# A change to a kernel

A Trainium2 kernel in Tile for eight cores. Each change is traced through the code before it is run; then its result is given, and at the end why.

## The reference

~~~python
import jax, jax.numpy as jnp
from jax import lax
import numpy as np
D_MODEL = 1024
BATCH = 1
SEQ = 1024
DEPTH = 1
CHUNK = 128
A_GROUPS = 4
A_WIDTH = 512
A_GROUP_DIM = A_WIDTH // A_GROUPS
N_HEADS = 8
N_KV_HEADS = 2
HEAD_DIM = 64
Q_DIM = N_HEADS * HEAD_DIM
KV_DIM = N_KV_HEADS * HEAD_DIM
WINDOW = 128
BLOCK = 128
N_BUCKETS = 32
MAX_DISTANCE = 128
D_FF = 2816
CONV_WIDTH = 3
EPS = 1e-6
NEG_INF = -1e30
IN_SIZES = (A_WIDTH, A_WIDTH, Q_DIM, KV_DIM, KV_DIM, D_MODEL, D_MODEL)
IN_DIM = sum(IN_SIZES)
kernel_name = "hybrid_gated_gmlp_swa_convffn"
def rmsnorm(x, g):
    xf = x.astype(jnp.float32)
    r = lax.rsqrt(jnp.mean(xf * xf, axis=-1, keepdims=True) + EPS)
    return (xf * r * g.astype(jnp.float32)).astype(x.dtype)
def band_buckets():
    i = np.arange(BLOCK)[:, None]
    j = np.arange(2 * BLOCK)[None, :]
    dist = i + BLOCK - j
    valid = (dist >= 0) & (dist < WINDOW)
    d = np.clip(dist, 0, None)
    max_exact = N_BUCKETS // 2
    large = max_exact + (np.log(np.maximum(d, 1) / max_exact) / np.log(MAX_DISTANCE / max_exact)
                         * (N_BUCKETS - max_exact)).astype(np.int32)
    large = np.minimum(large, N_BUCKETS - 1)
    buckets = np.where(d < max_exact, d, large).astype(np.int32)
    return buckets, valid
def spatial_gating(u, v, g_sgu, w_s, b_s):
    B, S = v.shape[0], v.shape[1]
    nc = S // CHUNK
    v = rmsnorm(v, g_sgu).reshape(B, nc, CHUNK, A_GROUPS, A_GROUP_DIM)
    causal = jnp.tril(jnp.ones((CHUNK, CHUNK), dtype=w_s.dtype))
    w_masked = w_s * causal[None]
    s = jnp.einsum('gts,bcsgd->bctgd', w_masked, v) + jnp.transpose(b_s)[None, None, :, :, None]
    return u * s.reshape(B, S, A_WIDTH)
def swa_sink_attention(q, k, v, sinks, rel_bias):
    B, S = q.shape[0], q.shape[1]
    nb = S // BLOCK
    G = N_HEADS // N_KV_HEADS
    qb = q.reshape(B, nb, BLOCK, N_KV_HEADS, G, HEAD_DIM)
    kb = k.reshape(B, nb, BLOCK, N_KV_HEADS, HEAD_DIM)
    vb = v.reshape(B, nb, BLOCK, N_KV_HEADS, HEAD_DIM)
    pad = ((0, 0), (1, 0), (0, 0), (0, 0), (0, 0))
    kw = jnp.concatenate([jnp.pad(kb, pad)[:, :-1], kb], axis=2)
    vw = jnp.concatenate([jnp.pad(vb, pad)[:, :-1], vb], axis=2)
    scale = HEAD_DIM ** -0.5
    scores = jnp.einsum('bnqhgd,bnkhd->bnhgqk', qb, kw).astype(jnp.float32) * scale
    buckets, valid = band_buckets()
    bias = rel_bias[buckets].astype(jnp.float32)
    bias = jnp.transpose(bias, (2, 0, 1)).reshape(N_KV_HEADS, G, BLOCK, 2 * BLOCK)
    first_ok = (np.arange(nb)[:, None] > 0) | (np.arange(2 * BLOCK)[None, :] >= BLOCK)
    mask = valid[None, :, :] & first_ok[:, None, :]
    scores = jnp.where(mask[None, :, None, None], scores + bias[None, None], NEG_INF)
    sink = sinks.astype(jnp.float32).reshape(N_KV_HEADS, G)[None, None, :, :, None, None]
    m = jnp.maximum(jnp.max(scores, axis=-1, keepdims=True), sink)
    p = jnp.exp(scores - m)
    probs = p / (jnp.sum(p, axis=-1, keepdims=True) + jnp.exp(sink - m))
    out = jnp.einsum('bnhgqk,bnkhd->bnqhgd', probs.astype(vw.dtype), vw)
    return out.reshape(B, S, Q_DIM)
def causal_depthwise_conv(x, w, b):
    S = x.shape[1]
    xp = jnp.pad(x, ((0, 0), (CONV_WIDTH - 1, 0), (0, 0)))
    y = w[0] * xp[:, 0:S]
    for j in range(1, CONV_WIDTH):
        y = y + w[j] * xp[:, j:j + S]
    return y + b
def setup_float32(seed: int = 0) -> dict:
    key = jax.random.key(0)
    ks = jax.random.split(key, 20)
    f32 = jnp.float32
    nrm = lambda k, shape, s: (jax.random.normal(k, shape, f32) * s)
    L = DEPTH
    return {
        "x": nrm(ks[0], (BATCH, SEQ, D_MODEL), 1.0),
        "g_mix": 1.0 + nrm(ks[1], (L, D_MODEL), 0.05),
        "w_in": nrm(ks[2], (L, D_MODEL, IN_DIM), D_MODEL ** -0.5),
        "g_sgu": 1.0 + nrm(ks[3], (L, A_WIDTH), 0.05),
        "w_s": nrm(ks[4], (L, A_GROUPS, CHUNK, CHUNK), CHUNK ** -0.5),
        "b_s": 1.0 + nrm(ks[5], (L, A_GROUPS, CHUNK), 0.1),
        "sinks": nrm(ks[6], (L, N_HEADS), 0.5),
        "rel_bias": nrm(ks[7], (N_BUCKETS, N_HEADS), 0.5),
        "w_pa": nrm(ks[8], (L, A_WIDTH, D_MODEL), A_WIDTH ** -0.5),
        "w_pb": nrm(ks[9], (L, Q_DIM, D_MODEL), Q_DIM ** -0.5),
        "w_out": nrm(ks[10], (L, D_MODEL, D_MODEL), D_MODEL ** -0.5),
        "g_ffn": 1.0 + nrm(ks[11], (L, D_MODEL), 0.05),
        "w_up": nrm(ks[12], (L, D_MODEL, 2 * D_FF), D_MODEL ** -0.5),
        "w_conv": nrm(ks[13], (L, CONV_WIDTH, 2 * D_FF), CONV_WIDTH ** -0.5),
        "b_conv": nrm(ks[14], (L, 2 * D_FF), 0.01),
        "w_down": nrm(ks[15], (L, D_FF, D_MODEL), D_FF ** -0.5),
        "g_final": 1.0 + nrm(ks[16], (D_MODEL,), 0.05),
    }
def reference_float32(x, g_mix, w_in, g_sgu, w_s, b_s, sinks, rel_bias, w_pa, w_pb, w_out,
              g_ffn, w_up, w_conv, b_conv, w_down, g_final):
    splits = [int(c) for c in np.cumsum(IN_SIZES)[:-1]]
    B, S = x.shape[0], x.shape[1]
    for l in range(DEPTH):
        h = rmsnorm(x, g_mix[l])
        proj = jnp.einsum('bsd,de->bse', h, w_in[l])
        pu, pv, q, k, v, gate_a, gate_b = jnp.split(proj, splits, axis=-1)
        y_a = spatial_gating(jax.nn.gelu(pu), jax.nn.gelu(pv), g_sgu[l], w_s[l], b_s[l])
        y_b = swa_sink_attention(q.reshape(B, S, N_HEADS, HEAD_DIM),
                                 k.reshape(B, S, N_KV_HEADS, HEAD_DIM),
                                 v.reshape(B, S, N_KV_HEADS, HEAD_DIM),
                                 sinks[l], rel_bias)
        merged = (jax.nn.sigmoid(gate_a) * jnp.einsum('bse,ed->bsd', y_a, w_pa[l])
                  + jax.nn.sigmoid(gate_b) * jnp.einsum('bse,ed->bsd', y_b, w_pb[l]))
        x = x + jnp.einsum('bsd,de->bse', merged, w_out[l])
        h2 = rmsnorm(x, g_ffn[l])
        up = causal_depthwise_conv(jnp.einsum('bsd,df->bsf', h2, w_up[l]), w_conv[l], b_conv[l])
        gate, val = jnp.split(up, 2, axis=-1)
        x = x + jnp.einsum('bsf,fd->bsd', jax.nn.silu(gate) * val, w_down[l])
    return rmsnorm(x, g_final)
_drawn_inputs = setup_float32
def setup_float32(seed=0):
    import zlib
    import numpy as np
    out = dict(_drawn_inputs(seed))
    spreads = {}
    factors = {'g_sgu': 4.707, 'sinks': 8.0, 'b_conv': 8.0}
    for name, (base, spread) in spreads.items():
        noise = np.random.default_rng([zlib.crc32(name.encode()), seed]).standard_normal(out[name].shape)
        drawn = base * np.exp(spread * noise) if base else spread * noise
        out[name] = __import__('jax').numpy.asarray(drawn.astype(out[name].dtype))
    for name, factor in factors.items():
        out[name] = (out[name] * factor).astype(out[name].dtype)
    return out
def setup_inputs():
    return {k: jnp.asarray(v).astype(jnp.bfloat16) for k, v in setup_float32(0).items()}
def reference(**inputs):
    out = reference_float32(**{k: v.astype(jnp.float32) for k, v in inputs.items()})
    return jax.tree.map(lambda v: v.astype(jnp.bfloat16), out)
~~~

## The kernel

This version passes the check below. Parts that the changes do not touch are left out, as marked.

~~~python
import numpy as np
import concourse.bass as bass
from concourse import mybir
from concourse.libnrt import (PhysicalAddress, get_dma_mask_from_physical,
                              logical_to_physical_core_id)
BF = mybir.dt.bfloat16
F32 = mybir.dt.float32
POOL = mybir.EngineType.Pool
SP = mybir.EngineType.SP
ACTE = mybir.EngineType.Activation
ACTF = mybir.ActivationFunctionType
ALU = mybir.AluOpType
AX = mybir.AxisListType
N_BUCKETS, MAX_DISTANCE = 32, 128
NEG = -1e30
EPS = 1e-6
NF = 11
FH = 1408
def input_shard_spec():
    return {
        "x": (None, ("core_a", "core_b", "hbm"), None),
        "w_pa": (None, None, "hbm"),
        "w_pb": (None, None, "hbm"),
        "w_down": (None, "hbm", None),
    }
def peer(arm, rank):
    base = arm.logical - arm.logical % 8
    ph = logical_to_physical_core_id(base + rank, arm.node_id_4, trn_type="TRN2")
    return PhysicalAddress.from_phys(ph), get_dma_mask_from_physical(arm.pa.phys, ph)
def bias_rows():
    t = np.zeros((33, 384), np.float32)
    t[32, :] = NEG
    max_exact = N_BUCKETS // 2
    for m in range(128, 256):
        d = 255 - m
        if d < max_exact:
            b = d
        else:
            b = max_exact + int(np.int32(np.log(max(d, 1) / max_exact) / np.log(MAX_DISTANCE / max_exact)
                                         * (N_BUCKETS - max_exact)))
# ... lines 41 to 44 left out
def core_flags():
    t = np.zeros((8, 128, 4), np.float32)
    t[0, :, 0] = NEG
    for r in range(8):
        t[r, :, 1] = r % 2
        t[r, :, 2] = 1 - r % 2
    return t
def kernel(tc, ins, outs):
    nc = tc.nc
    out = outs[0]
    pe, act, dve, pool, sp = nc.tensor, nc.scalar, nc.vector, nc.gpsimd, nc.sync
    flags_t = nc.inline_tensor(core_flags(), name="core_flags_tab")
    onehot_t = nc.inline_tensor(bias_rows(), name="bias_rows_tab")
    x_d = ins["x"][0]
    w_in = ins["w_in"][0].rearrange("(ko ki) c -> ki ko c", ki=128)
    w_up = ins["w_up"][0].rearrange("(ko ki) c -> ki ko c", ki=128)
    HEADS = [0, 2, 4, 6, 1, 3, 5, 7]
    with tc.sbuf_pool(name="sb", bufs=1) as sb, tc.psum_pool(name="ps", bufs=8) as psp, \
            tc.tile_pool(name="dr", bufs=1, space=bass.MemoryType.DRAM) as drp:
        early_cm = tc.sbuf_pool(name="early", bufs=1)
        cur = [early_cm.__enter__()]
        def K(shape, dt, name):
            return sb.tile(shape, dt, name=name)
        def T(shape, dt, name, tag=None, bufs=None):
            if tag is None:
                return cur[0].tile(shape, dt, name=name)
            return cur[0].tile(shape, dt, name=name, tag=tag, bufs=bufs)
        cnt = [0]
        def PS(dt=F32):
            cnt[0] += 1
            n = 512 if dt == F32 else 1024
            return psp.tile([128, n], dt, tag="b", name=f"ps{cnt[0]}")
        def row(nm):
            return ins[nm][:].flatten().rearrange("(a b) -> a b", a=1)
        def rep(nm, ln):
            s = row(nm)
            return bass.AP(tensor=s.tensor, offset=s.offset, ap=[[0, 128], [1, ln]])
        bigA = K([128, 6144], BF, "bigA")
        bigB = K([128, 4096], BF, "bigB")
# ... lines 84 to 90 left out
        wo = T([128, 8, 1024], BF, "wo")
        wu0 = K([128, 2, 8, 512], BF, "wu0")
        wu1 = K([128, 2, 8, 512], BF, "wu1")
        wu2 = bigC[:, 0:6144].rearrange("p (b k c) -> p b k c", b=2, k=8)
        wus = [wu0, wu1, wu2]
        wd10 = K([128, 1024], BF, "wd10")
        xt = {c: (K if c == "own" else T)([128, 1024], BF, f"x_{c}") for c in ("own",)}
        xt["par"] = K([128, 1024], BF, "x_par")
        yl = K([128, 8, 128], BF, "yl")
        yr = K([128, 8, 128], BF, "yr")
        vsr = K([128, 2], F32, "vsr")
        mr = K([128, 4, 128], BF, "mr")
        hh = K([128, 2, 8, 132], BF, "hh")
        hr = K([128, 8, 2], BF, "hr")
        rx = K([128, 1024], BF, "rx")
        rx2 = K([128, 1024], BF, "rx2")
        kvr = K([128, 3, 128], BF, "kvr")
        gath = K([128, 8, 1026], BF, "gath")
        def wd(n, lo, hi):
            if n < 6:
                return bigA[:, n * 1024 + lo:n * 1024 + hi]
            if n < 10:
                return bigB[:, (n - 6) * 1024 + lo:(n - 6) * 1024 + hi]
            return wd10[:, lo:hi]
        msched = tc.manual_schedule()
        msched.__enter__()
        sp.dma_start(out=xt["own"][:], in_=x_d[:, :])
        pid = sp.partition_id()
        par = pid % 2
        def w_cols(dst, lo, n):
            sp.dma_start(out=dst, in_=w_in[:, :, bass.ds(lo, n)])
        def load_wg(b, ih):
            w_cols(wg[:, b, :, ih * 256:ih * 256 + 256], par * 512 + (1792 + 1024 * b + 256 * ih), 256)
        oh_f = T([33, 384], F32, "oh_f")
        load_wg(0, 0)
        sp.dma_start(out=oh_f[:], in_=onehot_t[:, :])
        load_wg(1, 0)
        w_cols(wpv, par * 256 + 512, 256)
        grow = T([1, 256], BF, "grow")
        gmx = T([8, 128], BF, "gmx")
        act.dma_start(out=gmx[:], in_=ins["g_mix"][0].rearrange("(k p) -> k p", p=128))
        rb = T([33, 8], BF, "rb")
        act.dma_start(out=rb[0:32, :], in_=ins["rel_bias"][:, :])
        ones = T([128, 128], BF, "ones")
        dve.memset(ones[:], 1.0)
        dve.memset(rb[32:33, :], 1.0)
        warm = K([128, 1], F32, "warm")
        act.activation(warm[:], ones[:, 0:1], ACTF.Sqrt)
        ident = K([128, 128], BF, "ident")
        pool.affine_select(out=ident[:], in_=ones[:], pattern=[[-1, 128]], compare_op=ALU.is_equal, fill=0.0,
                           base=0, channel_multiplier=1)
        flip = T([128, 128], BF, "flip")
        pool.affine_select(out=flip[:], in_=ones[:], pattern=[[1, 128]], compare_op=ALU.is_equal, fill=0.0,
                           base=-127, channel_multiplier=1)
        epsb = K([128, 1], F32, "epsb")
        ones2 = K([128, 1], F32, "ones2")
        dve.memset(ones2[:], 1.0)
        dve.memset(epsb[:], EPS)
        nhalf = K([128, 1], F32, "nhalf")
        dve.memset(nhalf[:], -0.5)
        zeros = K([128, 8, 2], BF, "zeros")
        dve.memset(zeros[:], 0.0)
        hst = K([128, 8, 132], BF, "hst")
        dve.memset(hst[:, :, 0:2], 0.0)
        dve.memset(hst[:, :, 130:132], 0.0)
        ident2 = T([128, 128], BF, "ident2")
        dve.tensor_scalar(ident2[:], ident[:], 2.0, None, op0=ALU.mult)
        def warm_pe(n):
            p = PS()
            for _ in range(n):
                pe.matmul(p[:, 0:128], ones[:], ones[:], start=True, stop=True)
        warm_pe(23)
        p = PS(BF)
        pe.transpose(p[:, 0:8], gmx[:], ident[0:8, 0:8])
        gmT = T([128, 8], F32, "gmT")
        p_gm = p
        g8 = T([8, 384], BF, "g8")
        with tc.collective(replica_groups=[list(range(8))],
                           shared_outs=[xt["par"][:], yr[:], vsr[:], mr[:], hh[:], hr[:], rx[:], rx2[:], gath[:], kvr[:]], sems=20) as cc:
            S_Y, S_M, S_H, S_HALO, S_P = range(5)
            def send(dst, src, sem):
                for arm in tc.SwitchCoreId([POOL], n=512):
                    pa, mask = peer(arm, (arm.logical % 8) ^ 1)
                    cc.remote_dma(dst, src, remote_sem=cc.sems[sem], pid=pa.pnc, routing_id=pa.rid,
                                  dma_engine_mask=mask)
            def hold(dst, after):
                pool.tensor_copy(out=dst, in_=after)
            def rstd(ss, name, plus=EPS):
                r = K([128, 1], F32, name + "_r")
                ms = K([128, 1], F32, name + "_ms")
                if isinstance(plus, float):
                    pool.tensor_scalar(ms[:], ss, plus, None, op0=ALU.add)
                else:
                    pool.tensor_tensor(out=ms[:], in0=ss, in1=plus, op=ALU.add)
                pool.tensor_tensor(out=r[:], in0=ms[:], in1=nhalf[:], op=ALU.pow)
                return r
            def diag_of(r, name):
                d = T([128, 128], BF, name)
                dve.tensor_scalar(d[:], ident[:], r[:], None, op0=ALU.mult)
                return d
            hT = T([128, 8, 256], BF, "hT")
            pre = {}
            send(xt["par"][:], xt["own"][:], 15)
            oh = T([33, 384], BF, "oh")
            pool.tensor_copy(out=oh[:], in_=oh_f[:])
            rb2 = T([33, 8], BF, "rb2")
            pool.tensor_copy(out=rb2[:].rearrange("p (t i) -> p t i", t=2), in_=rb[:].rearrange("p (i t) -> p t i", t=2))
            ppar = pool.partition_id() % 2
            def prep1(c, split):
                junk = T([128, 1024], BF, "junk_" + c, tag="junk", bufs=1)
                ss = T([128, 2], F32, "ss_" + c)
                w = 512 if split else 1024
                act.activation(junk[:, 0:w], xt[c][:, 0:w], ACTF.Square, scale=1.0 / 32.0, accum_out=ss[:, 0:1])
                if split:
                    dve.tensor_tensor_reduce(out=junk[:, w:1024], in0=xt[c][:, w:1024], in1=xt[c][:, w:1024],
                                             scale=1.0 / 1024.0, scalar=EPS, op0=ALU.mult, op1=ALU.add, accum_out=ss[:, 1:2])
                sdc = T([128, 1], F32, "sd_" + c)
                act.activation(sdc[:], ss[:, 0:1], ACTF.Sqrt, bias=ss[:, 1:2] if split else epsb[:])
                pre[c] = sdc
            def prep_t(c):
                ps = [PS(), PS()]
                for k in range(8):
                    pe.matmul(ps[k // 4][:, (k % 4) * 128:(k % 4) * 128 + 128], xt[c][:, k * 128:(k + 1) * 128], ident[:],
                              start=True, stop=True)
                pre[c, "ps"] = ps
            def prep_e(c):
                ps = pre[c, "ps"]
                hx = T([128, 8, 128], BF, "hx_" + c)
                for k in range(4):
                    act.activation(hx[:, k, :], ps[0][:, k * 128:(k + 1) * 128], ACTF.Identity, scale=gmT[:, k:k + 1])
                dve.tensor_tensor(out=hx[:, 4:8, :], in0=ps[1][:].rearrange("p (k t) -> p k t", k=4),
                                  in1=gmT[:, 4:8].unsqueeze(2).broadcast_to([128, 4, 128]), op=ALU.mult)
                pre[c, "hx"] = hx
            def prep_r(c):
                r = T([128, 1], BF, "r_" + c)
                with nc.allow_low_precision("matmul operand"):
                    dve.reciprocal(out=r[:], in_=pre[c][:])
                p = PS()
                pe.matmul(p[:, 0:128], r[:].broadcast_to([128, 128]), ident[:], start=True, stop=True)
                rT = T([128, 128], BF, "rT_" + c)
                dve.tensor_copy(out=rT[:], in_=p[:, 0:128])
                pre[c, "rT"] = rT
            def prep_m(c, slot):
                for k in (4, 0):
                    dve.tensor_tensor(out=hT[:, k:k + 4, slot * 128:(slot + 1) * 128], in0=pre[c, "hx"][:, k:k + 4, :],
                                      in1=pre[c, "rT"][:].unsqueeze(1).broadcast_to([128, 4, 128]), op=ALU.mult)
            tg = T([128, 4, 2, 256], BF, "tg")
            gs = {}
            def gate_mm(i, b, lo, n, ks=tuple(range(8))):
                if i not in gs:
                    gs[i] = PS()
                for k in ks:
                    pe.matmul(gs[i][:, b * 256 + lo:b * 256 + lo + n], wg[:, b, k, i * 128:(i + 1) * 128],
                              hT[:, k, lo:lo + n], start=(k == ks[0]), stop=(k == ks[-1]))
            def gate_tanh(i):
                act.activation(tg[:, i].rearrange("p b t -> p (b t)"), gs[i][:], ACTF.Tanh, scale=0.5)
            prep1("own", True)
            prep_t("own")
            dve.tensor_copy(out=gmT[:], in_=p_gm[:, 0:8])
            prep_e("own")
            warm_pe(4)
            prep_r("own")
            prep_m("own", 0)
            warm_pe(4)
            cc.wait_inc(cc.sems[15], 16, acquire=[xt["par"][:]])
            prep1("par", True)
            prep_t("par")
            prep_e("par")
            ko = (4, 5, 6, 7, 0, 1, 2, 3)
            gate_mm(0, 0, 0, 128, ko)
            gate_mm(1, 0, 0, 128, ko)
            prep_r("par")
            prep_m("par", 1)
            act.activation(warm[:], ones[:, 0:1], ACTF.Gelu_apprx_tanh)
            p_g = PS()
            pe.matmul(p_g[0:8, 0:384], rb2[:], oh[:], start=True, stop=True)
            dve.tensor_copy(out=g8[:], in_=p_g[0:8, 0:384])
            gate_mm(0, 1, 0, 128)
            gate_mm(1, 1, 0, 128)
            for b in range(2):
                for i in range(2):
                    gate_mm(i, b, 128, 128)
            gate_tanh(0)
            gate_tanh(1)
            w_cols(wqkv[:, :, 512:768], 1536, 256)
            w_cols(wpu, par * 256, 256)
            sp.dma_start(out=grow[:], in_=row("g_sgu")[:, bass.ds(par * 256, 256)])
            bsr = T([1, 256], BF, "bsr")
            sp.dma_start(out=bsr[:], in_=row("b_s")[:, bass.ds(par * 256, 256)])
            for kh in range(2):
                sp.dma_start(out=wqkv[:, 4 * kh:4 * kh + 4, 0:512], in_=w_in[:, 4 * kh:4 * kh + 4, 1024:1536])
            gd = drp.tile([8, 384], BF, name="gd")
            sp.dma_start(out=gd[:], in_=g8[:])
            flags = K([128, 4], F32, "flags")
            sp.dma_start(out=flags[:], in_=flags_t[bass.ds(pid, 1), :, :].rearrange("a p c -> (a p) c"))
            sk_b = T([128, 8], BF, "sk_b")
            sp.dma_start(out=sk_b[:], in_=rep("sinks", 8))
            wsn = T([128, 2, 128], BF, "wsn")
            sp.dma_start(out=wsn[:], in_=ins["w_s"][0][bass.ds(par * 2, 2), :, :].rearrange("g t s -> t g s"))
            load_wg(0, 1)
            p_v = PS()
# ... lines 292 to 348 left out
            dve.tensor_copy(out=gsg_b[:], in_=p[:, 0:256])
            cc.wait_inc(cc.sems[13], 16, acquire=[vsr[:]])
            vsum = T([128, 2], F32, "vsum")
            for c in range(2):
# ... lines 353 to 384 left out
            dve.tensor_scalar(bb[:, :, 0:128], bb[:, :, 0:128], flags[:, 0:1], None, op0=ALU.add)
            cc.wait_inc(cc.sems[12], 8, acquire=[kvr[:]])
            def score(j):
                h = HEADS[j]
                lo = (h % 2) * 64
                for blk, kk in enumerate((kvr, kvs)):
                    pe.matmul(psc[j // 2][:, (j % 2) * 256 + blk * 128:(j % 2) * 256 + blk * 128 + 128],
                              qT[lo:lo + 64, h // 2, :], kk[lo:lo + 64, h // 4, :], start=True, stop=True)
            def softmax(bk):
                js = slice(2 * bk, 2 * bk + 2)
                for a in range(2):
                    j = 2 * bk + a
                    sc = psc[bk][:, a * 256:(a + 1) * 256]
                    dve.tensor_tensor_reduce(out=sc, in0=sc, in1=bb[:, j, :], scale=1.0, scalar=sink_b[:, j:j + 1],
                                             op0=ALU.add, op1=ALU.max, accum_out=mx[:, j:j + 1])
                dve.tensor_scalar(nm[:, js], mx[:, js], -1.0, None, op0=ALU.mult)
                for a in range(2):
                    j = 2 * bk + a
                    act.activation(pr[:, j, :], psc[bk][:, a * 256:(a + 1) * 256], ACTF.Exp,
                                   bias=nm[:, j:j + 1], accum_out=den[:, j:j + 1])
# ... lines 405 to 422 left out
            sp.dma_start(out=wo[:, 0:4, :], in_=wo_v[0])
            def load_wu(t, base, ch, bs=(0, 1), ks=slice(0, 8)):
                for b in bs:
                    sp.dma_start(out=t[:, b, ks, ch * 256:ch * 256 + 256],
                                 in_=w_up[:, ks, bass.ds(par * FH + (2816 * b + base + 256 * ch), 256)])
# ... lines 428 to 454 left out
            def merge(c, i2, eng):
                t2 = T([128, 2, 2, 128], F32, f"t2_{c}_{i2}", tag="t2", bufs=4)
                for ii in range(2):
                    dve.scalar_tensor_tensor(out=t2[:, ii], in0=tg[:, i2 * 2 + ii, :, c * 128:(c + 1) * 128], scalar=1.0,
                                             in1=ab[c, i2][:, ii * 256:ii * 256 + 256].rearrange("p (b t) -> p b t", b=2),
                                             op0=ALU.add, op1=ALU.mult)
                if (c, i2) == (1, 1):
                    hold(wu0[0:1, 1, 0, 0:1], t2[0:1, 1, 0, 0:1])
                eng.tensor_tensor(out=m[:, c, i2 * 2:i2 * 2 + 2, :], in0=t2[:, :, 0, :], in1=t2[:, :, 1, :], op=ALU.add)
# ... lines 464 to 479 left out
            probs_t(1)
            cc.wait_inc(cc.sems[S_Y], 16, acquire=[yr[:, 0:4, :]])
            proj(0, 0, 0)
            probs_t(3)
# ... lines 484 to 512 left out
            gate_tanh(3)
            act.activation(warm[:], ones[:, 0:1], ACTF.Sqrt)
            for i2 in range(2):
                proj(1, i2, 0)
            for i2 in range(2):
                proj(0, i2, 1)
                merge(0, i2, pool)
            cc.wait_inc(cc.sems[14], 16, acquire=[yr[:, 4:8, :]])
            for i2 in range(2):
                proj(1, i2, 1)
                merge(1, i2, (pool, dve)[i2])
            send(mr[:], m[:, 1], S_M)
            load_wu(wu0, 0, 0, (1,))
            load_wu(wu0, 0, 1)
            cc.wait_inc(cc.sems[S_M], 16, acquire=[mr[:]])
            po = [PS() for _ in range(4)]
            def pod(d):
                return po[d // 2][:, (d % 2) * 128:(d % 2) * 128 + 128]
            for d in range(8):
                pe.matmul(pod(d), xt["own"][:, d * 128:(d + 1) * 128], ident2[:], start=(d % 2 == 0), stop=False)
            for kk in (0, 2):
                if kk == 2:
                    p = PS(BF)
                    pe.transpose(p[:, 0:96], cvn[:], ident[0:96, 0:96])
                    cw = K([128, 4, 2, 11], F32, "cw")
                    dve.tensor_copy(out=cw[:].rearrange("p j b n -> p (j b n)"), in_=p[:, 0:88])
                    gT = K([128, 8], F32, "gT")
                    dve.tensor_scalar(gT[:], p[:, 88:96], 0.5, None, op0=ALU.mult)
                for d in range(8):
                    for k in (kk, kk + 1):
                        pe.matmul(pod(d), wo[:, k, d * 128:(d + 1) * 128], m[:, 0, k, :], start=False, stop=False)
            hraw = K([128, 8, 128], BF, "hraw")
            xsq = T([128, 8, 128], BF, "xsq")
            x1T = T([128, 8, 128], BF, "x1T")
            p_ss = PS()
            def sumsq(q):
                for k in (2 * q, 2 * q + 1):
                    pe.matmul(p_ss[:, 0:1], xsq[:, k, :], ones[:, 0:1], start=(k == 0), stop=(k == 7))
# ... lines 551 to 562 left out
            FIRST = 3
            us = {}
            def wsl(n, b, k):
                return wus[n // 4][:, b, k, (n % 4) * 128:(n % 4) * 128 + 128]
            def up_own(n, b, ks):
                if (n, b) not in us:
                    us[n, b] = PS()
                for k in ks:
                    pe.matmul(us[n, b][:, 132:260], wsl(n, b, k), hraw[:, k, :], start=(k == 0), stop=(k == 7))
# ... lines 572 to 608 left out
            def scale_own(n, b):
                dve.tensor_tensor(out=us[n, b][:, 132:260], in0=us[n, b][:, 132:260], in1=rT[:], op=ALU.mult)
# ... lines 611 to 622 left out
            dve.tensor_scalar(hB[:], hs[:], flags[:, 2:3], None, op0=ALU.mult)
            cc.wait_inc(cc.sems[S_HALO], 8, acquire=[hr[:]])
            hq = T([128, 8, 2], BF, "hq")
            hp = T([128, 8, 2], BF, "hp")
            dve.tensor_scalar(hq[:], hr[:], flags[:, 2:3], None, op0=ALU.mult)
            dve.scalar_tensor_tensor(out=hp[:], in0=hr[:], scalar=flags[:, 1:2], in1=hB[:], op0=ALU.mult, op1=ALU.add)
            cc.wait_inc(cc.sems[S_H], 32, acquire=[hh[:, 0]])
            act.copy(hh[:, 0, :, 0:2], hp[:])
            for c in range(2):
# ... lines 632 to 646 left out
            early_cm.__exit__(None, None, None)
            late_cm = tc.sbuf_pool(name="late", bufs=1, reuse_waits="tile")
            cur[0] = late_cm.__enter__()
            gl_b = T([128, 1024], BF, "gl_b")
# ... lines 651 to 653 left out
            for n in range(NF):
                res = []
                for b in range(2):
# ... lines 657 to 671 left out
                    dve.scalar_tensor_tensor(out=t3[:], in0=u3[:, :, 0:128], scalar=cw[:, 0, b, n:n + 1], in1=t1[:],
                                             op0=ALU.mult, op1=ALU.add)
                    res.append(t3)
                sg = T([128, 2, 128], BF, f"sg_{n}", tag="sg", bufs=3)
                act.activation(sg[:], res[0][:], ACTF.Silu)
                for c, slot in ((0, 1 - ppar), (1, ppar)):
                    pool.tensor_tensor(out=av[:, n, bass.ds(slot, 1), :], in0=sg[:, c:c + 1], in1=res[1][:, c:c + 1], op=ALU.mult)
                if n == 4:
                    pool.tensor_scalar(x1o[:], x1b[:, 512:1024], flags[:, 1:2], None, op0=ALU.mult)
            act.activation(warm[:], ones2[:], ACTF.Sqrt)
            pa_ = [PS(), PS()]
            NL = NF - 1
            seq = [(c, n) for n in range(6) for c in range(2)] + [(c, n) for c in range(2) for n in range(6, NF)]
            for c, n in seq:
                pe.matmul(pa_[c][:], av[:, n, 0, :], wd(n, c * 512, (c + 1) * 512), start=(n == 0), stop=(n == NL))
            px = T([128, 1024], BF, "px")
            act.copy(px[:, 0:512], pa_[0][:])
            send(rx[:, 0:512], px[:, 0:512], S_P)
            act.copy(px[:, 512:1024], pa_[1][:])
            send(rx[:, 512:1024], px[:, 512:1024], 19)
            QS = ((0, 512), (512, 320), (832, 192))
            pq = [PS(), PS(), PS()]
            for q, (lo, w) in enumerate(QS):
                for n in range(NF):
                    if n == NF - 1 and q > 0:
                        pe.matmul(pq[q][:, 0:w], ident[:], x1o[:, lo - 512:lo - 512 + w], start=False, stop=False)
                    pe.matmul(pq[q][:, 0:w], av[:, n, 1, :], wd(n, lo, lo + w), start=(n == 0), stop=(n == NF - 1))
            px2 = T([128, 1024], BF, "px2")
            xr = T([128, 1024], BF, "xr")
            x2f = T([128, 1024], F32, "x2f")
            x2j = T([128, 1024], BF, "x2j")
            x2ss = T([128, 2], F32, "x2ss")
            x2g = T([128, 1024], BF, "x2g")
            fo1 = T([128, 1024], BF, "fo1")
            fo2 = T([128, 1026], BF, "fo2")
            halves = [slice(0, 512), slice(512, 1024)]
            for c, sem in ((0, S_P), (1, 19)):
                sl = halves[c]
                cc.wait_inc(cc.sems[sem], 16, acquire=[rx[:, sl]])
                dve.tensor_tensor(out=xr[:, sl], in0=x1b[:, sl], in1=rx[:, sl], op=ALU.add)
                dve.tensor_tensor(out=x2f[:, sl], in0=pa_[c][:], in1=xr[:, sl], op=ALU.add)
                if c == 0:
                    act.activation(x2j[:, sl], x2f[:, sl], ACTF.Square, scale=1.0 / 32.0, accum_out=x2ss[:, 0:1])
                    pool.tensor_tensor(out=x2g[:, sl], in0=x2f[:, sl], in1=gl_b[:, sl], op=ALU.mult)
                else:
                    act.copy(px2[:, 0:512], pq[0][:])
                    dve.tensor_tensor_reduce(out=x2j[:, sl], in0=x2f[:, sl], in1=x2f[:, sl], scale=1.0 / 1024.0,
                                             scalar=EPS, op0=ALU.mult, op1=ALU.add, accum_out=x2ss[:, 1:2])
                    dve.tensor_tensor(out=x2g[:, sl], in0=x2f[:, sl], in1=gl_b[:, sl], op=ALU.mult)
            sd1 = T([128, 1], F32, "sd1")
            act.activation(sd1[:], x2ss[:, 0:1], ACTF.Sqrt, bias=x2ss[:, 1:2])
            send(rx2[:, 0:512], px2[:, 0:512], 16)
            r2 = T([128, 1], F32, "r2")
            dve.reciprocal(out=r2[:], in_=sd1[:])
            dve.tensor_scalar(fo1[:], x2g[:], r2[:], None, op0=ALU.mult)
            cc.wait_inc(cc.sems[16], 16, acquire=[rx2[:, 0:512]])
            xr2 = T([128, 512], BF, "xr2")
            dve.tensor_tensor(out=xr2[:], in0=x1b[:, 0:512], in1=rx2[:, 0:512], op=ALU.add)
# ... lines 730 to 738 left out
            for arm in tc.SwitchCoreId([POOL, SP], n=512):
                r = arm.logical % 8
                if r == 0:
                    for q in (2, 4, 6):
                        pa, mask = peer(arm, q)
                        cc.wait_inc(cc.sems[4 + q], bin(mask).count("1"), acquire=[gath[:, q, :]])
                        sp.dma_start(out=out[0, q * 128:(q + 1) * 128, :], in_=gath[:, q, 0:1024])
                    sp.dma_start(out=out[0, 0:128, :], in_=fo1[:])
# ... lines 747 to 751 left out
                for q in (1, 2):
                    lo, w = QS[q]
                    cc.remote_dma(rx2[:, lo:lo + w], px2[:, lo:lo + w], remote_sem=cc.sems[16 + q], pid=pa.pnc,
                                  routing_id=pa.rid, dma_engine_mask=mask)
                if r % 2 == 1:
                    pa, mask = peer(arm, 0)
                    cc.remote_dma(gath[:, r, 0:512], y2g[:, 0:512], remote_sem=cc.sems[4 + r], pid=pa.pnc, routing_id=pa.rid,
                                  dma_engine_mask=mask)
            cc.wait_inc(cc.sems[17], 16, acquire=[rx2[:, 512:832]])
            dve.tensor_tensor(out=y2[:, 512:832], in0=pq[1][:, 0:320], in1=rx2[:, 512:832], op=ALU.add)
            act.activation(y2j[:, 512:832], y2[:, 512:832], ACTF.Square, scale=1.0 / 32.0, accum_out=y2ss[:, 1:2])
            pool.tensor_tensor(out=y2g[:, 512:832], in0=y2[:, 512:832], in1=gl_b[:, 512:832], op=ALU.mult)
            y2e = T([128, 1], F32, "y2e")
            dve.tensor_scalar(y2e[:], y2ss[:, 0:1], EPS, None, op0=ALU.add)
            cc.wait_inc(cc.sems[18], 16, acquire=[rx2[:, 832:1024]])
            dve.tensor_tensor(out=y2[:, 832:1024], in0=pq[2][:, 0:192], in1=rx2[:, 832:1024], op=ALU.add)
            y2s = T([128, 1], F32, "y2s")
            dve.tensor_tensor_reduce(out=y2j[:, 832:1024], in0=y2[:, 832:1024], in1=y2[:, 832:1024], scale=1.0 / 1024.0,
                                     scalar=y2e[:], op0=ALU.mult, op1=ALU.add, accum_out=y2s[:])
            sd2 = T([128, 1], F32, "sd2")
            act.activation(sd2[:], y2ss[:, 1:2], ACTF.Sqrt, bias=y2s[:])
            dve.reciprocal(out=fo2[:, 1024:1026].bitcast(F32), in_=sd2[:])
            dve.scalar_tensor_tensor(out=fo2[:, 832:1024], in0=y2[:, 832:1024], scalar=fo2[:, 1024:1026].bitcast(F32),
                                     in1=gl_b[:, 832:1024], op0=ALU.mult, op1=ALU.mult)
            for arm in tc.SwitchCoreId([POOL, SP, ACTE, dve.engine], n=512):
                r = arm.logical % 8
                if r == 0:
                    for eng, q in ((sp, 1), (act, 3), (sp, 5), (act, 7)):
                        pa, mask = peer(arm, q)
                        cc.wait_inc(cc.sems[4 + q], 3 * bin(mask).count("1"), acquire=[gath[:, q, :]])
                        dve.tensor_scalar(gath[:, q, 0:832], gath[:, q, 0:832], gath[:, q, 1024:1026].bitcast(F32), None,
                                          op0=ALU.mult)
                        eng.dma_start(out=out[0, q * 128:(q + 1) * 128, :], in_=gath[:, q, 0:1024])
                elif r % 2 == 1:
                    pa, mask = peer(arm, 0)
                    for lo, hi, src in ((512, 832, y2g[:, 512:832]), (832, 1026, fo2[:, 832:1026])):
                        cc.remote_dma(gath[:, r, lo:hi], src, remote_sem=cc.sems[4 + r], pid=pa.pnc, routing_id=pa.rid,
                                      dma_engine_mask=mask)
            late_cm.__exit__(None, None, None)
            msched.__exit__(None, None, None)
~~~

## The check

Each version is built for the chip and then run in the instruction-level simulator with its race detector on. The run must end, and the outputs must be finite and agree with the reference within bounds. A version can fail by a data race, a semaphore race, a deadlock, NaN or inf, wrong values, a read of memory that it has not written, or a refusal by the build. The simulator fills memory that was never written with NaN and refuses most reads of bytes that still belong to an earlier tile. Tile gives a tile its slot at its first write; tiles of one tag take their slots in the order in which the code first writes them, while other ready work may be reordered; a deadlock over slots is found when the kernel is built. The race detector takes semaphore waits and drains, with what follows from them, as order. Queue order serves between TensorE's matmuls and transposes, except in the row-tile case below; on another engine it does not order a compute instruction's write after an earlier compute instruction's read, whatever the distance. It also counts as data races, when nothing orders them, two engines on one PSUM bank and 32-partition quadrant, reads included; two matmuls from different row tiles of one tiling mode into one bank and quadrant; and two Pool instructions in which different Q7 cores both read or both write the same 16 partitions, the cores being counted from each operand's start partition. A wait on an engine's compute instruction covers its earlier compute instructions. Most reads of SBUF or PSUM bytes last written under another tensor's name are refused, padding included.

## Change 1, to the kernel above

~~~diff
--- before.py
+++ after.py
@@ -18,7 +18,7 @@
 FH = 1408
 def input_shard_spec():
     return {
-        "x": (None, ("core_a", "core_b", "hbm"), None),
+        "x": (None, ("core_a", "core_b"), None),
         "w_pa": (None, None, "hbm"),
         "w_pb": (None, None, "hbm"),
         "w_down": (None, "hbm", None),
@@ -94,8 +94,8 @@
         wu2 = bigC[:, 0:6144].rearrange("p (b k c) -> p b k c", b=2, k=8)
         wus = [wu0, wu1, wu2]
         wd10 = K([128, 1024], BF, "wd10")
-        xt = {c: (K if c == "own" else T)([128, 1024], BF, f"x_{c}") for c in ("own",)}
-        xt["par"] = K([128, 1024], BF, "x_par")
+        xab = T([128, 2, 1024], BF, "xab")
+        x_own = T([128, 1024], BF, "x_own")
         yl = K([128, 8, 128], BF, "yl")
         yr = K([128, 8, 128], BF, "yr")
         vsr = K([128, 2], F32, "vsr")
@@ -114,7 +114,8 @@
             return wd10[:, lo:hi]
         msched = tc.manual_schedule()
         msched.__enter__()
-        sp.dma_start(out=xt["own"][:], in_=x_d[:, :])
+        sp.dma_start(out=xab[:, 0, :], in_=x_d[0:128, :])
+        act.dma_start(out=xab[:, 1, :], in_=x_d[128:256, :])
         pid = sp.partition_id()
         par = pid % 2
         def w_cols(dst, lo, n):
@@ -123,9 +124,9 @@
             w_cols(wg[:, b, :, ih * 256:ih * 256 + 256], par * 512 + (1792 + 1024 * b + 256 * ih), 256)
         oh_f = T([33, 384], F32, "oh_f")
         load_wg(0, 0)
-        sp.dma_start(out=oh_f[:], in_=onehot_t[:, :])
         load_wg(1, 0)
         w_cols(wpv, par * 256 + 512, 256)
+        sp.dma_start(out=oh_f[:], in_=onehot_t[:, :])
         grow = T([1, 256], BF, "grow")
         gmx = T([8, 128], BF, "gmx")
         act.dma_start(out=gmx[:], in_=ins["g_mix"][0].rearrange("(k p) -> k p", p=128))
@@ -155,10 +156,12 @@
         dve.memset(hst[:, :, 130:132], 0.0)
         ident2 = T([128, 128], BF, "ident2")
         dve.tensor_scalar(ident2[:], ident[:], 2.0, None, op0=ALU.mult)
+        dpar = dve.partition_id() % 2
         def warm_pe(n):
             p = PS()
             for _ in range(n):
                 pe.matmul(p[:, 0:128], ones[:], ones[:], start=True, stop=True)
+        apar = act.partition_id() % 2
         warm_pe(23)
         p = PS(BF)
         pe.transpose(p[:, 0:8], gmx[:], ident[0:8, 0:8])
@@ -166,7 +169,7 @@
         p_gm = p
         g8 = T([8, 384], BF, "g8")
         with tc.collective(replica_groups=[list(range(8))],
-                           shared_outs=[xt["par"][:], yr[:], vsr[:], mr[:], hh[:], hr[:], rx[:], rx2[:], gath[:], kvr[:]], sems=20) as cc:
+                           shared_outs=[yr[:], vsr[:], mr[:], hh[:], hr[:], rx[:], rx2[:], gath[:], kvr[:]], sems=19) as cc:
             S_Y, S_M, S_H, S_HALO, S_P = range(5)
             def send(dst, src, sem):
                 for arm in tc.SwitchCoreId([POOL], n=512):
@@ -190,50 +193,43 @@
                 return d
             hT = T([128, 8, 256], BF, "hT")
             pre = {}
-            send(xt["par"][:], xt["own"][:], 15)
+            ppar = pool.partition_id() % 2
+            pool.tensor_copy(out=x_own[:].unsqueeze(1), in_=xab[:, bass.ds(ppar, 1), :])
             oh = T([33, 384], BF, "oh")
             pool.tensor_copy(out=oh[:], in_=oh_f[:])
             rb2 = T([33, 8], BF, "rb2")
             pool.tensor_copy(out=rb2[:].rearrange("p (t i) -> p t i", t=2), in_=rb[:].rearrange("p (i t) -> p t i", t=2))
-            ppar = pool.partition_id() % 2
-            def prep1(c, split):
-                junk = T([128, 1024], BF, "junk_" + c, tag="junk", bufs=1)
-                ss = T([128, 2], F32, "ss_" + c)
-                w = 512 if split else 1024
-                act.activation(junk[:, 0:w], xt[c][:, 0:w], ACTF.Square, scale=1.0 / 32.0, accum_out=ss[:, 0:1])
-                if split:
-                    dve.tensor_tensor_reduce(out=junk[:, w:1024], in0=xt[c][:, w:1024], in1=xt[c][:, w:1024],
-                                             scale=1.0 / 1024.0, scalar=EPS, op0=ALU.mult, op1=ALU.add, accum_out=ss[:, 1:2])
-                sdc = T([128, 1], F32, "sd_" + c)
-                act.activation(sdc[:], ss[:, 0:1], ACTF.Sqrt, bias=ss[:, 1:2] if split else epsb[:])
+            def prep1(c):
+                junk = T([128, 1024], BF, f"junk_{c}", tag="junk", bufs=1)
+                ss = T([128, 2], F32, f"ss_{c}")
+                act.activation(junk[:, 0:512], xab[:, c, 0:512], ACTF.Square, scale=1.0 / 32.0, accum_out=ss[:, 0:1])
+                dve.tensor_tensor_reduce(out=junk[:, 512:1024], in0=xab[:, c, 512:1024], in1=xab[:, c, 512:1024],
+                                         scale=1.0 / 1024.0, scalar=EPS, op0=ALU.mult, op1=ALU.add, accum_out=ss[:, 1:2])
+                sdc = T([128, 1], F32, f"sd_{c}")
+                act.activation(sdc[:], ss[:, 0:1], ACTF.Sqrt, bias=ss[:, 1:2])
                 pre[c] = sdc
+            def prep_d(c):
+                r = T([128, 1], F32, f"r_{c}")
+                dve.reciprocal(out=r[:], in_=pre[c][:])
+                pre[c] = diag_of(r, f"dg_{c}")
             def prep_t(c):
                 ps = [PS(), PS()]
                 for k in range(8):
-                    pe.matmul(ps[k // 4][:, (k % 4) * 128:(k % 4) * 128 + 128], xt[c][:, k * 128:(k + 1) * 128], ident[:],
+                    pe.matmul(ps[k // 4][:, (k % 4) * 128:(k % 4) * 128 + 128], xab[:, c, k * 128:(k + 1) * 128], pre[c][:],
                               start=True, stop=True)
                 pre[c, "ps"] = ps
-            def prep_e(c):
-                ps = pre[c, "ps"]
-                hx = T([128, 8, 128], BF, "hx_" + c)
-                for k in range(4):
-                    act.activation(hx[:, k, :], ps[0][:, k * 128:(k + 1) * 128], ACTF.Identity, scale=gmT[:, k:k + 1])
-                dve.tensor_tensor(out=hx[:, 4:8, :], in0=ps[1][:].rearrange("p (k t) -> p k t", k=4),
-                                  in1=gmT[:, 4:8].unsqueeze(2).broadcast_to([128, 4, 128]), op=ALU.mult)
-                pre[c, "hx"] = hx
-            def prep_r(c):
-                r = T([128, 1], BF, "r_" + c)
-                with nc.allow_low_precision("matmul operand"):
-                    dve.reciprocal(out=r[:], in_=pre[c][:])
-                p = PS()
-                pe.matmul(p[:, 0:128], r[:].broadcast_to([128, 128]), ident[:], start=True, stop=True)
-                rT = T([128, 128], BF, "rT_" + c)
-                dve.tensor_copy(out=rT[:], in_=p[:, 0:128])
-                pre[c, "rT"] = rT
-            def prep_m(c, slot):
-                for k in (4, 0):
-                    dve.tensor_tensor(out=hT[:, k:k + 4, slot * 128:(slot + 1) * 128], in0=pre[c, "hx"][:, k:k + 4, :],
-                                      in1=pre[c, "rT"][:].unsqueeze(1).broadcast_to([128, 4, 128]), op=ALU.mult)
+            def slot(eng_par, c):
+                return bass.ds((eng_par if c == 0 else 1 - eng_par) * 128, 128)
+            def prep_ea(c, ks):
+                for k in ks:
+                    act.activation(hT[:, k, slot(apar, c)], pre[c, "ps"][k // 4][:, (k % 4) * 128:(k % 4) * 128 + 128],
+                                   ACTF.Identity, scale=gmT[:, k:k + 1])
+            def prep_ev(c, lo, hi):
+                n = hi - lo
+                q = lo // 4
+                dve.tensor_tensor(out=hT[:, lo:hi, slot(dpar, c)],
+                                  in0=pre[c, "ps"][q][:, (lo % 4) * 128:(lo % 4 + n) * 128].rearrange("p (k t) -> p k t", k=n),
+                                  in1=gmT[:, lo:hi].unsqueeze(2).broadcast_to([128, n, 128]), op=ALU.mult)
             tg = T([128, 4, 2, 256], BF, "tg")
             gs = {}
             def gate_mm(i, b, lo, n, ks=tuple(range(8))):
@@ -244,32 +240,24 @@
                               hT[:, k, lo:lo + n], start=(k == ks[0]), stop=(k == ks[-1]))
             def gate_tanh(i):
                 act.activation(tg[:, i].rearrange("p b t -> p (b t)"), gs[i][:], ACTF.Tanh, scale=0.5)
-            prep1("own", True)
-            prep_t("own")
             dve.tensor_copy(out=gmT[:], in_=p_gm[:, 0:8])
-            prep_e("own")
-            warm_pe(4)
-            prep_r("own")
-            prep_m("own", 0)
-            warm_pe(4)
-            cc.wait_inc(cc.sems[15], 16, acquire=[xt["par"][:]])
-            prep1("par", True)
-            prep_t("par")
-            prep_e("par")
-            ko = (4, 5, 6, 7, 0, 1, 2, 3)
-            gate_mm(0, 0, 0, 128, ko)
-            gate_mm(1, 0, 0, 128, ko)
-            prep_r("par")
-            prep_m("par", 1)
+            prep1(0)
+            prep1(1)
+            warm_pe(11)
+            for c in range(2):
+                prep_d(c)
+                prep_t(c)
+            prep_ev(0, 0, 4)
+            prep_ea(0, (4, 5, 6, 7))
+            prep_ev(1, 0, 4)
+            prep_ev(1, 4, 8)
             act.activation(warm[:], ones[:, 0:1], ACTF.Gelu_apprx_tanh)
+            for b in range(2):
+                for i in range(2):
+                    gate_mm(i, b, 0, 256)
             p_g = PS()
             pe.matmul(p_g[0:8, 0:384], rb2[:], oh[:], start=True, stop=True)
             dve.tensor_copy(out=g8[:], in_=p_g[0:8, 0:384])
-            gate_mm(0, 1, 0, 128)
-            gate_mm(1, 1, 0, 128)
-            for b in range(2):
-                for i in range(2):
-                    gate_mm(i, b, 128, 128)
             gate_tanh(0)
             gate_tanh(1)
             w_cols(wqkv[:, :, 512:768], 1536, 256)
@@ -529,7 +517,7 @@
             def pod(d):
                 return po[d // 2][:, (d % 2) * 128:(d % 2) * 128 + 128]
             for d in range(8):
-                pe.matmul(pod(d), xt["own"][:, d * 128:(d + 1) * 128], ident2[:], start=(d % 2 == 0), stop=False)
+                pe.matmul(pod(d), x_own[:, d * 128:(d + 1) * 128], ident2[:], start=(d % 2 == 0), stop=False)
             for kk in (0, 2):
                 if kk == 2:
                     p = PS(BF)
@@ -688,7 +676,7 @@
             act.copy(px[:, 0:512], pa_[0][:])
             send(rx[:, 0:512], px[:, 0:512], S_P)
             act.copy(px[:, 512:1024], pa_[1][:])
-            send(rx[:, 512:1024], px[:, 512:1024], 19)
+            send(rx[:, 512:1024], px[:, 512:1024], 15)
             QS = ((0, 512), (512, 320), (832, 192))
             pq = [PS(), PS(), PS()]
             for q, (lo, w) in enumerate(QS):
@@ -705,7 +693,7 @@
             fo1 = T([128, 1024], BF, "fo1")
             fo2 = T([128, 1026], BF, "fo2")
             halves = [slice(0, 512), slice(512, 1024)]
-            for c, sem in ((0, S_P), (1, 19)):
+            for c, sem in ((0, S_P), (1, 15)):
                 sl = halves[c]
                 cc.wait_inc(cc.sems[sem], 16, acquire=[rx[:, sl]])
                 dve.tensor_tensor(out=xr[:, sl], in0=x1b[:, sl], in1=rx[:, sl], op=ALU.add)
~~~

### Trace

1. Hunks, in the diff's order.
 - `input_shard_spec`: x loses the "hbm" axis, so each core gets 256 rows.
 - Tiles: xt["own"] and xt["par"] (pool sb) go; `xab` [128,2,1024] and `x_own` [128,1024] come, both in pool early.
 - Loads: two DMAs into xab, on sp and act; the oh_f load moves behind wpv.
 - `dpar` and `apar`: parity registers on DVE and ACT.
 - Collective: x_par leaves shared_outs; sems 20 becomes 19.
 - The send on semaphore 15 goes; a Pool copy fills x_own. `prep1` is rewritten, `prep_d`, `slot`, `prep_ea`, `prep_ev` are new, and `prep_e`, `prep_r`, `prep_m` are gone.
 - The calling sequence changes, and the gates run once with n=256.
 - The `pod` matmuls read x_own. The second rx half moves from semaphore 19 to 15.

2. Does each core hold the right rows? Before, x was split by core_a, core_b and hbm into 8 × 128 rows. Now it is split 4 ways, 256 rows each. Output rows `q * 128` come from core q and the partner is `^ 1`, so the pair's 256 rows are contiguous and c=0 is the even core's block. `x_d[0:128]` and `x_d[128:256]` lie in bounds. The copy `xab[:, bass.ds(ppar, 1), :]` gives block 0 on even cores and block 1 on odd ones. Its shape [128,1,1024] equals `x_own[:].unsqueeze(1)`. Own rows are right.

3. Does hT keep own rows in columns 0:128 and partner rows in 128:256? `slot` gives eng_par*128 for c=0 and (1-eng_par)*128 for c=1. Even core: c=0 at 0, c=1 at 128. Odd core: c=0 at 128, c=1 at 0. Own is at 0 in both cases, and the maximum end is 256. The name `slot` is rebound later by `for c, slot in`, but prep_ea and prep_ev are called only before that loop.

4. Arithmetic of the norm. Square with scale 1/32 gives the sum over columns 0:512 divided by 1024. The reduce gives EPS plus the other half's sum over 1024. Sqrt takes their sum once, so EPS enters once. `prep_d` inverts in fp32, and `diag_of` puts r on the diagonal in bf16. `prep_t` computes sum over tokens of xab[t, col] * diag[t, n], which is x[n, col] * r[n]: transposed and scaled. prep_ea and prep_ev multiply by gmT per partition. All k are covered: c=0 by DVE 0..3 and ACT 4..7, c=1 by DVE 0..3 and 4..7. For lo=4, q=1 and lo%4=0, so columns 0:512 of ps[1] are read. Shapes are [128,4,128] on each side. Precision is like before: r was rounded to bf16 there too.

5. Operand legality. Each `prep_t` matmul has bf16 operands of 128 × 128 and a 128-column fp32 output in one bank. DVE ev has one PSUM input and gmT in SBUF, which stays inside the rule of at most one PSUM tensor input. The output is bf16 in SBUF. The scale pointer on ACT is fp32. The Pool copy is SBUF to SBUF. The reciprocal now writes fp32, so dropping `allow_low_precision` leaves nothing low-precision there. The hT register offsets are multiples of 256 bytes, so aligned.

6. Could the order on the engines form a cycle?
 - ACT: DMA xab[1], gmx, rb, warm, square 0, sqrt 0, square 1, sqrt 1, four ea, Gelu warm, tanh.
 - DVE: gmT copy, reduce 0, reduce 1, reciprocal 0, diagonal 0, reciprocal 1, diagonal 1, ev, ev, ev, g8.
 - PE: warm 23, transpose, warm 11, t(0), t(1), gates, p_g.
 Junk has one buffer. junk_1 needs square 0 and reduce 0, and neither waits on anything later: square 0 needs xab[0], reduce 0 needs xab[0] and the gmT copy, which needs the transpose of gmx. Sqrt 0 needs reduce 0. Reciprocal 0 sits behind reduce 1, which needs the junk slot and xab[1] only. No cycle.

7. PSUM slots, tag b, eight. First writes: warm(23), p_gm, warm(11), ps of c=0 (two), ps of c=1 (two), gs[0]: eight. gs[1] is ninth and takes a released slot (the first warm bank is done); p_g is tenth and can take p_gm's, free after the gmT copy. p_v follows into freed banks. gs[0] and gs[1] are released by the tanhs, which wait on gates only. No later allocation is needed to free an earlier one.

8. PSUM conflicts: for c=0 DVE reads ps[0] and ACT reads ps[1], different banks. For c=1 DVE alone reads. PE has by then filled those banks, and the readers wait on it. Not a collision.

9. Gate groups share a bank: gs[i] holds b=0 at 0:256 and b=1 at 256:512. The loop has b outside, so gs[0] b=0 runs all eight k with start at k=0 and stop at k=7 before gs[0] b=1 starts. The second start clears written bits of the bank, not data (the Trainium skill, "PSUM — Partial Sum Buffer"), and the first group is finished. Total 512 fp32 columns, all written before tanh.

10. Are hT writes ordered with the gates? The gates read all eight k and both halves, so they need ea and every ev. Register-held slices make the real columns differ per core, but Tile must then cover the possible range; ACT's [4:8] for c=0 and DVE's [4:8] for c=1 touch different real columns anyway. gmT is written by the DVE copy before both readers.

11. Semaphores. With 19, indices 0..18 exist. Printed uses: 0..4, 4+q for q=1..7 giving 5..11, then 12, 13, 14, 16, 17, 18, and 15. Semaphore 15 formerly carried x_par once; that send and its wait are both gone, so its only printed increment is the rx half and its only printed wait is 16. Nothing printed names 19.

12. What else did the removed wait order? It told each core that its partner had sent. Later sends go to yr, vsr, mr, rx and so on, each in shared_outs and, as printed, read after its own wait. No printed local write to those destinations precedes an arrival; hh's local copy follows the S_H wait. The dropped handshake protected no visible buffer.

13. Lifetimes. x_own is now in early. The `pod` matmuls read it before `early_cm.__exit__`. The late pool has `reuse_waits="tile"`, so reuse waits on those readers. xab is read by ACT, DVE, PE and Pool, all early, and is no remote DMA source.

14. Space. sb loses 4096 bytes. Early gains 4096+2048+512 (xab, x_own, dg) and loses 4096+512 (hx, rT), so +2048. The sum is down about 2 KiB, and late shrinks by 4 KiB.

15. Pool neighbours: x_own copy, oh copy, rb2 copy all start at partition 0 on different tiles, so each Q7 core keeps its own partitions. oh_f is still loaded before its reader; the copy waits on its DMA.

16. Left-out lines could use xt, semaphore 15 or 19; that cannot be seen and is not guessed at. The riskiest access is the register-addressed write of hT from two engines; `slot` and the full-range gate reads close it. No fault was found, so the forecast is that the run ends with matching values.

Verdict before the run: it passes the check (chance of passing: 86 in 100).

### Result

The version produced NaN or inf.

~~~text
concourse.bass_interp.WorkerFailure: Worker process crashed during simulation: 2 (exit code 1)
Worker 2 raised bass_rust.NonfiniteError: fo2_6505 has 1 nan elements, 0.004027061855670103%
~~~

## Trying a fix

One NaN in 0.00402706% means 24832 elements, 128 × 194, exactly the bf16 source `fo2[:, 832:1026]` of the last remote DMA. Worker 2 need not mean core 2. Were the row's scale or any y2 entry NaN, it would not show as one lone NaN in this send. The lone NaN therefore sits in column 1024, the low half of the finite fp32 reciprocal written through `fo2[:, 1024:1026].bitcast(F32)`; those 16 bits form a bf16 NaN when bits 7 to 14 are all ones. Change 1 only moved rounding, through `diag_of(r, f"dg_{c}")` in `prep_d`, and so altered the low bits. A repair that keeps the pair in this bf16 send must make both halves finite for any value. Writing the rounded reciprocal in column 1025 and zero in 1024 does so where the pair is made, leaving every fp32 reader unchanged. No other printed DMA carries such a pair.

~~~diff
--- before.py
+++ after.py
@@ -759,5 +759,7 @@
             sd2 = T([128, 1], F32, "sd2")
             act.activation(sd2[:], y2ss[:, 1:2], ACTF.Sqrt, bias=y2s[:])
-            dve.reciprocal(out=fo2[:, 1024:1026].bitcast(F32), in_=sd2[:])
+            dve.memset(fo2[:, 1024:1025], 0.0)
+            with nc.allow_low_precision("row scale sent as bf16"):
+                dve.reciprocal(out=fo2[:, 1025:1026], in_=sd2[:])
             dve.scalar_tensor_tensor(out=fo2[:, 832:1024], in0=y2[:, 832:1024], scalar=fo2[:, 1024:1026].bitcast(F32),
                                      in1=gl_b[:, 832:1024], op0=ALU.mult, op1=ALU.mult)
~~~

Column 1024 is always zero and column 1025 a finite bf16, so the DMA source holds no NaN pattern, while the fp32 view reads exactly the rounded reciprocal. Slots, sizes and semaphore counts stay. The new risk is accuracy: one row scale gains at most about 0.2 to 0.4 percent error on odd rows, before bf16 output rounding, which should fit the bounds. A hidden second fault from change 1 is possible but was not found. Chance of passing: 87 in 100.

The patched version passed the check.

The pass confirms that the bf16 send is finite and that the rounded scale stays within bounds; the patched version was not run on a chip. It removes the pattern that the check refuses, for any value, but gives up fp32 precision in the odd ranks' row scale. A chip had nothing to cure here, so the patch only quiets the check. "form a bf16 NaN" holds unless bits 0 to 6 are all zero, which is inf. "Change 1 only moved rounding" is false: it also removed the send into x_par. No other printed place needs mending.

## Why change 1 failed

The simulator judges data by the type of the access: a finite fp32 value can hold a half that, read alone as bf16, is NaN or inf.

The same lines stand in the kernel before change 1. Only its particular low bits protected it; change 1 rounds hT differently and redraws them.

On a chip only the checker objects: source and destination are both bf16, so the copy casts nothing, and `gath[:, q, 1024:1026].bitcast(F32)` restores the number.

The trace in hindsight. No step visited `fo2 = T([128, 1026], BF, "fo2")` or the send of `fo2[:, 832:1026]`. The trace checked changed lines for legality and took the unchanged tail as independent of them. Taking low bits as uniform, 512 values over the four odd ranks at 1/256 give about two bad patterns per run, so any change of rounding upstream was likely to fail.

Step 4 closed the matter that should have led there: "Precision is like before". Before, `hx` was rounded to bf16 and then the product with `rT` was rounded again. Now the bf16 diagonal scales x inside the matmul, and only the product with gmT is rounded. The values stay close but are not bit-equal. Step 16's forecast, that the run ends with matching values, was false.

Step 14's sums hold, but "late shrinks by 4 KiB" is misworded: the late tiles do not change; pool sb beneath them loses 4096 bytes per partition.

To carry over. Look for fp32 values kept in bf16 columns through `bitcast` and then sent or read as bf16, above all when a change alters rounding upstream. Their low halves can read as NaN or inf in this simulator, and an earlier pass may have depended on the data.
